# A change to a kernel

A Trainium2 kernel in raw Bass for eight cores. Each change is traced through the code before it is run; then its result is given, and at the end why.

## The inputs

From the reference program:

~~~python
D_MODEL = 1024
BATCH = 16
SEQ = 4096
DEPTH = 1
CHUNK = 128
SG_HEADS = 8
SG_WIDTH = D_MODEL
SG_HEAD_DIM = SG_WIDTH // SG_HEADS
CV_WIDTH = D_MODEL
CV_K = 31
FFN_DIM = 2816
FFN_K = 3
EPS = 1e-6
IN_COLS = 2 * SG_WIDTH + 2 * CV_WIDTH + 2 * D_MODEL
def setup_inputs(seed: int = 0) -> dict:
    key = jax.random.key(seed)
    ks = jax.random.split(key, 20)
    f32 = jnp.float32
    L, D = DEPTH, D_MODEL
    def nrm(k, shape, scale):
        return jax.random.normal(k, shape, f32) * scale
    return {
        "x": jax.random.normal(ks[0], (BATCH, SEQ, D), f32),
        "norm1_g": 1.0 + nrm(ks[1], (L, D), 0.02),
        "w_in": nrm(ks[2], (L, D, IN_COLS), D ** -0.5),
        "sg_ln_g": 1.0 + nrm(ks[3], (L, SG_WIDTH), 0.02),
        "sg_ln_b": nrm(ks[4], (L, SG_WIDTH), 0.02),
        "sg_w": nrm(ks[5], (L, SG_HEADS, CHUNK, CHUNK), CHUNK ** -0.5),
        "sg_b": 1.0 + nrm(ks[6], (L, SG_HEADS, CHUNK), 0.1),
        "w_a_out": nrm(ks[7], (L, SG_WIDTH, D), SG_WIDTH ** -0.5),
        "cv_dw_w": nrm(ks[8], (L, CV_K, CV_WIDTH), CV_K ** -0.5),
        "cv_dw_b": nrm(ks[9], (L, CV_WIDTH), 0.02),
        "cv_ln_g": 1.0 + nrm(ks[10], (L, CV_WIDTH), 0.02),
        "cv_ln_b": nrm(ks[11], (L, CV_WIDTH), 0.02),
        "w_b_out": nrm(ks[12], (L, CV_WIDTH, D), CV_WIDTH ** -0.5),
        "w_o": nrm(ks[13], (L, D, D), D ** -0.5),
        "norm2_g": 1.0 + nrm(ks[14], (L, D), 0.02),
        "w_up": nrm(ks[15], (L, D, 2 * FFN_DIM), D ** -0.5),
        "ffn_dw_w": nrm(ks[16], (L, FFN_K, FFN_DIM), FFN_K ** -0.5),
        "ffn_dw_b": nrm(ks[17], (L, FFN_DIM), 0.02),
        "w_down": nrm(ks[18], (L, FFN_DIM, D), FFN_DIM ** -0.5),
        "final_g": 1.0 + nrm(ks[19], (D,), 0.02),
    }
~~~

## The kernel

This version passes the check below. Parts that the changes do not touch are left out, as marked.

~~~python
import numpy as np
from contextlib import ExitStack
import concourse.bass as bass
import concourse.mybir as mybir
from concourse.bass_utils import run_bass_kernel_spmd
F32 = mybir.dt.float32
BF16 = mybir.dt.bfloat16
AF = mybir.ActivationFunctionType
ALU = mybir.AluOpType
D = 1024
SEQ = 4096
NSEQ = 2
T = 512
NT = SEQ // T
NK = NSEQ * NT
# ... lines 16 to 21 left out
OUT = 98
NWQ = 42
NWIN = NSEQ * NWQ
HGR = OUT * (NWQ - 1) + 128
# ... lines 26 to 28 left out
GLEN = 128 * D + 256
# ... lines 30 to 44 left out
class Banks:
    def __init__(self):
        self.at = {}
        self.fills = [0] * 8
        self.turn = 0
    def rotate(self, key, nbank):
        b = self.turn % nbank
        self.turn = (b + 1) % nbank
        self.put(key, b)
# ... lines 54 to 78 stand in the diff
            for n in CONV_IN.get(16 * k + s, ()):
                P.rotate(("cv", n), 8)
        for hd in range(8):
            P.rotate(("u", k, hd), 8)
            if hd >= 2:
                P.rotate(("mix", k, hd - 2), 8)
            for n in CONV_IN.get(16 * k + 8 + hd, ()):
                P.rotate(("cv", n), 8)
        for hd in range(6, 8):
            P.rotate(("mix", k, hd), 8)
    for k in range(NK):
        for ob in range(8):
            P.rotate(("ga", k, ob), 6)
            P.rotate(("gb", k, ob), 6)
            P.rotate(("ya", k, ob), 6)
            if k == 0 and ob < 2:
                for j in (2 * ob, 2 * ob + 1):
                    P.put(("cbt", 0, j, 0), 6)
# ... lines 97 to 105 stand in the diff
            if k + 1 < NK and idx in WO_CBT:
                P.put(("cbt", k + 1, WO_CBT[idx], 0), 6)
                P.put(("cbt", k + 1, WO_CBT[idx], 1), 7)
    for k in range(NK):
        for fb in range(NFB):
# ... lines 111 to 119 stand in the diff
NRING = 9
UP_LAST = {}
for _c in range(5):
    UP_LAST[2 * _c] = ("gB", 4 * _c + 3)
    UP_LAST[2 * _c + 1] = ("val", 4 * _c + 3)
UP_LAST[10] = ("val", NFB - 1)
# ... lines 126 to 128 left out
    at = {}
# ... lines 130 to 144 left out
    return at
def build_nc():
    nc = bass.Bass("TRN2", target_bir_lowering=False)
    dt_in = lambda name, shape: nc.dram_tensor(name, shape, F32, kind="ExternalInput")
    x_d = dt_in("x", [NSEQ, SEQ, D])
    wm = dt_in("wm", [18, 128, 8 * T])
# ... lines 151 to 157 stand in the diff
    nTs = nc.dram_tensor("nTs", [NK, 128, 8 * T], BF16, kind="Internal")
    yaps = nc.dram_tensor("yaps", [NK, 128, 8 * T], BF16, kind="Internal")
    hgs = nc.dram_tensor("hgs", [NSEQ, HGR, D], BF16, kind="Internal")
    tapb = nc.dram_tensor("tapb", [128, GLEN // 128], BF16, kind="Internal")
    cvs = nc.dram_tensor("cvs", [8, OUT, NWIN, 128], F32, kind="Internal")
    hs = nc.dram_tensor("hs", [NSEQ, SEQ, D], F32, kind="Internal")
    n2s = nc.dram_tensor("n2s", [NSEQ, D, SEQ + 2], BF16, kind="Internal")
    wcb = nc.dram_tensor("wcb", [10, 128, 8 * T], BF16, kind="Internal")
    wupb = nc.dram_tensor("wupb", [11, 128, 8 * T], BF16, kind="Internal")
    wdnb = nc.dram_tensor("wdnb", [2, 128, NFB * T], BF16, kind="Internal")
    P = plan_banks()
    R = plan_ring()
    SB0 = 16512
    with ExitStack() as es:
        def at(name, shape, off, dt=F32):
# ... lines 173 to 179 stand in the diff
        ss = at("ss", [128, 8], 1280); ms = at("ms", [128, 8], 1312); rstd = at("rstd", [128, 8], 1344)
        bst = at("bst", [128, 4, 2, 6], 1376); mv = at("mv", [128, 4, 2], 1568)
        vr = at("vr", [128, 4], 1600); vrs = at("vrs", [128, 4], 1632)
        bst2 = at("bst2", [128, 4, 2, 6], 1664); mv2 = at("mv2", [128, 4, 2], 1856)
        vr2 = at("vr2", [128, 4], 1888); vrs2 = at("vrs2", [128, 4], 1920)
        xt = [at("xt%d" % i, [128, 6, NWIN], 12288 + 1024 * i, BF16) for i in range(4)]
        wsT = at("wsT", [128, D], 2048, BF16)
        Bh = at("Bh", [128, 8, 128], 4096)
# ... lines 188 to 193 stand in the diff
        junk1 = at("junk1", [128, D], 65536, BF16)
        xa = [at("xa%d" % i, [128, 4, D], 100352 + 16384 * i) for i in range(2)]
        wag = [at("wag%d" % i, [128, 8, T], 133120 + 8192 * i, BF16) for i in range(4)]
        zer = at("zer", [128, D], 174080, BF16)
        vbuf = [at("vbuf%d" % i, [128, D], 32768 + 4096 * i) for i in range(2)]
        vhat = at("vhat", [128, 4096], 40960, BF16)
        yapo = at("yapo", [128, 8, T], 49152, BF16)
        ut = [at("ut%d" % i, [128, T], 57344 + 2048 * i) for i in range(3)]
        t1 = [at("t1_%d" % i, [128, T], 63488 + 2048 * i) for i in range(2)]
# ... lines 203 to 209 left out
        xc = at("xc", [128, 4, D], 40960)
        merged = at("merged", [128, 8, T], 57344, BF16)
        n2r = at("n2r", [128, 4096], 65536, BF16)
        n2T = at("n2T", [128, 8, T], 73728, BF16)
        gat = [at("gat%d" % i, [128, T], 90112 + 2048 * i) for i in range(2)]
        gbt = [at("gbt%d" % i, [128, T], 94208 + 2048 * i) for i in range(2)]
        junk2 = at("junk2", [128, D], 98304, BF16)
        cvo = at("cvo", [128, 4, D], 174080)
        cboT = at("cboT", [128, 8, T], 190464, BF16)
        b_rep = at("b_rep", [128, D], 198656)
        cbr = [at("cbr%d" % i, [128, D], 202752 + 2048 * i, BF16) for i in range(2)]
        mat = [at("mat%d" % i, [128, T], 206848 + 2048 * i) for i in range(2)]
        ring = [at("ring%d" % i, [128, 8, T], 100352 + 8192 * i, BF16) for i in range(NRING)]
        n2w = [at("n2w%d" % i, [128, 8, N2W + 2], 174080 + 8256 * i, BF16) for i in range(2)]
        fin = at("fin", [128, 4, D], 190592)
        xd = [at("xd%d" % i, [128, 4, D], (16384, 57344)[i]) for i in range(2)]
        act = at("act", [128, NFB * T], 32768, BF16)
        junk3 = at("junk3", [128, D], 55296, BF16)
# ... lines 228 to 240 stand in the diff
        wuv_ld = [sem("wuv_ld%d" % i) for i in range(4)]
        wc_ld = [sem("wc_ld%d" % i) for i in range(10)]
        vec_ld = sem("vec_ld")
        sgb_ld = sem("sgb_ld")
        rep_ld = sem("rep_ld")
        brp_ld = sem("brp_ld")
# ... lines 247 to 250 left out
        nt_st = [sem("nt_st%d" % i) for i in range(2)]
# ... lines 252 to 262 left out
        prep = [sem("prep%d" % i) for i in range(8)]
        r_ld = [sem("r_ld%d" % i) for i in range(NRING)]
        n2_ld = [sem("n2_ld%d" % i) for i in range(2)]
        xd_ld = [sem("xd_ld%d" % i) for i in range(2)]
        out_st = sem("out_st")
        cst_ok = sem("cst_ok")
# ... lines 269 to 276 stand in the diff
        vg_ok = sem("vg_ok")
        vbs_ok = sem("vbs_ok"); vmv_ok = sem("vmv_ok")
        vst_ok = sem("vst_ok")
        vrs_ok = sem("vrs_ok")
        vh_ok = sem("vh_ok")
        ug_ok = sem("ug_ok")
# ... lines 283 to 297 left out
        ns2_d = sem("ns2_d"); ns2_a = sem("ns2_a")
        n2_a = sem("n2_a")
# ... lines 300 to 309 left out
        def rep_row(r):
            return bass.AP(reps_d, r * D, [[0, 128], [1, D]])
# ... lines 312 to 316 left out
                    t = T * i + 128 * j + 127 - p
                    w, m = divmod(t, OUT)
                    n = min(m + 1, 128 - p)
                    yield p, n, j, ((OUT - 1 - m) * NWIN + q * NWQ + w) * 128
                    p += n
        CVO_N = [len(list(cvo_pieces(k))) for k in range(NK)]
# ... lines 323 to 328 stand in the diff
            e.dma_start(out=Bh[:].rearrange("p h i -> p (h i)"), in_=rep_row(4)).then_inc(sgb_ld, 16)
# ... lines 330 to 337 stand in the diff
                e.dma_start(out=nT[k % 2][:].rearrange("p b t -> p (b t)"), in_=nTs.ap()[k]).then_inc(nt_ld[k % 2], 16)
            def load_wc(i):
                e.wait_ge(prep[i % 8], 16 * (i // 8 + 1))
                e.dma_start(out=wc[i][:].rearrange("p b c -> p (b c)"), in_=wcb.ap()[i]).then_inc(wc_ld[i], 16)
            def load_xw(c, q):
                src = bass.AP(hgs, q * HGR * D + c * 128, [[D, 128], [OUT * D, NWQ], [1, 128]])
                e.dma_start(out=xw[c % 2][:, q * NWQ:(q + 1) * NWQ, :], in_=src).then_inc(xw_ld[c % 2], 16)
# ... lines 345 to 352 stand in the diff
            b, u = P[("a", NK - 2, 7)]
            e.wait_ge(full[b], u)
            load_nT(0, 0)
            def load_yapc(k):
                e.wait_ge(ya_st, 16 * (k + 1))
                e.dma_start(out=yapc[:].rearrange("p b t -> p (b t)"), in_=yaps.ap()[k]).then_inc(ya_ld, 16)
# ... lines 359 to 370 left out
            for k in range(NK):
                for s in range(16):
                    for n in CONV_IN.get(16 * k + s, ()):
# ... lines 374 to 385 left out
                if k == 13:
                    e.wait_ge(cv_st, 16 * 8)
                    load_cvo(e, 0)
                    e.dma_start(out=b_rep[:], in_=rep_row(2)).then_inc(brp_ld, 16)
                    e.dma_start(out=g_rep[:], in_=rep_row(1)).then_inc(brp_ld, 16)
# ... lines 391 to 399 left out
                if k == 13:
# ... lines 401 to 403 left out
                    e.dma_start(out=fg_rep[:], in_=rep_row(3)).then_inc(fg_ld, 16)
# ... lines 405 to 411 left out
            for k in range(NK - 1):
# ... lines 413 to 423 left out
                e.wait_ge(ns2_d, 2 * (k + 1))
                e.wait_ge(ns2_a, 2 * (k + 1))
                e.wait_ge(h_st, 16 * (k + 1))
                e.dma_start(out=xc[:], in_=rows_of(x_d, q, i)).then_inc(xc_ld, 16)
            def load_n2w(k):
# ... lines 429 to 431 left out
                src = n2s.ap()[q].rearrange("(cb p) t -> p cb t", p=128)[:, :, i * T:i * T + N2W]
                e.dma_start(out=n2w[k % 2][:, :, 0:N2W], in_=src).then_inc(n2_ld[k % 2], 16)
# ... lines 434 to 479 left out
                        load_ring(("dn", k, half, part))
            e.wait_ge(out_st, 16 * (NK + 3))
        def load_cvo(e, k):
            for p, n, j, off in cvo_pieces(k):
                src = bass.AP(cvs, off, [[NWIN * 128, n], [OUT * NWIN * 128, 8], [1, 128]])
                e.dma_start(out=cvo[p:p + n, j, :].rearrange("p (c d) -> p c d", c=8), in_=src).then_inc(cvo_ld, 16)
# ... lines 486 to 498 stand in the diff
            for i, blk in ((0, G), (1, A)):
                e.dma_start(out=flat(wag[i]), in_=wm.ap()[blk]).then_inc(wag_ld[i], 16)
            def rms_pow(c0, cnt, n, done):
# ... lines 502 to 509 stand in the diff
                if i >= 8:
                    e.wait_ge(prep[i % 8], 16 * (i // 8))
                e.dma_start(out=wcb.ap()[i], in_=wm.ap()[WC[i]]).then_inc(prep[i % 8], 16)
            rms_pow(0, ms_ok, 1, rs_ok)
            e.wait_ge(wag_ld[1], 16)
            for i, blk in ((2, G + 1), (3, A + 1)):
# ... lines 516 to 518 left out
            for k in range(NK):
                q, i = TILES[k]
                if k == 0:
                    rms_pow(0, ms_ok, 2, rs_ok)
# ... lines 523 to 537 left out
                if k + 2 < NK:
                    rms_pow(0, ms_ok, k + 3, rs_ok)
# ... lines 540 to 542 left out
            def yap(k, hd):
# ... lines 544 to 551 left out
                e.tensor_tensor(out=yapo[:, hd, :], in0=t1[hd % 2][:], in1=ut[hd % 3][:], op=ALU.mult).then_inc(yap_ok, 1)
# ... lines 553 to 555 left out
            for k in range(NK):
                for s in range(16):
# ... lines 558 to 565 left out
                    for n in CONV_IN.get(16 * k + s, ()):
# ... lines 567 to 582 left out
            def store_n2(k):
                q, i = TILES[k]
                e.wait_ge(n2_a, 8 * (k + 1))
                dst = n2s.ap()[q].rearrange("(cb p) t -> p cb t", p=128)[:, :, 1 + i * T:1 + (i + 1) * T]
                e.dma_start(out=dst, in_=n2T[:]).then_inc(n2_st, 16)
# ... lines 588 to 608 left out
                    e.dma_start(out=rows_of(out_d, q, i), in_=fin[:]).then_inc(out_st, 16)
                else:
                    for j in range(4):
                        e.wait_ge(fin_ok, 4 * k + j + 1)
                        e.dma_start(out=out_d.ap()[q, i * T + 128 * j:i * T + 128 * (j + 1), :], in_=fin[:, j, :]).then_inc(out_st, 16)
        def act_program(e):
# ... lines 615 to 643 stand in the diff
                    b, u = P[("g", k, s)]
                    e.wait_ge(full[b], u)
                    if n >= 4:
                        e.wait_ge(hg_ok, n - 3)
                    e.activation(out=sg[n % 4][:], in_=pbs[b][:], func=AF.Sigmoid).then_inc(sig_ok, 1)
                    if k == 0 and 2 <= s <= 3:
                        if s == 2:
                            e.wait_ge(x_ld[1], 16)
# ... lines 652 to 660 stand in the diff
                        square1(k + 2, s - 4)
            def store_yap(k):
                e.wait_ge(yap_ok, 8 * (k + 1))
                e.dma_start(out=yaps.ap()[k], in_=yapo[:].rearrange("p b t -> p (b t)")).then_inc(ya_st, 16)
            def turn(slot):
                for n in CONV_IN.get(slot, ()):
# ... lines 667 to 672 left out
                    e.activation(out=xt[n % 4][:, 0:nch, :], in_=xw[c % 2][:, :, ch:ch + nch].rearrange("p w c -> p c w"),
                                 func=AF.Copy).then_inc(xt_ok, 1)
            for k in range(NK):
                for s in range(8):
# ... lines 677 to 682 left out
                    e.activation(out=vbuf[j % 2][:, half * T:(half + 1) * T], in_=pbs[b][:],
# ... lines 684 to 686 left out
                for hd in range(8):
# ... lines 688 to 697 left out
                    e.activation(out=ut[hd % 3][:], in_=pbs[b][:], func=AF.Gelu_apprx_tanh).then_inc(ug_ok, 1)
# ... lines 699 to 704 left out
            def evac_cb(k, j):
# ... lines 706 to 710 left out
                e.activation(out=cboT[:, 0:4, j * 128:(j + 1) * 128], in_=pbs[b][:].rearrange("p (a b) -> p a b", a=4),
                             func=AF.Copy).then_inc(ct_a, 1)
            def square2(k, j):
                e.wait_ge(h_ok, 8 * k + 4 + j + 1)
                if 4 * k + j:
                    e.wait_ge(sq2_ok, 4 * k + j)
                e.activation(out=junk2[:], in_=xc[:, j, :], func=AF.Square, accum_out=ss[:, 4 + j:5 + j]).then_inc(sq2_ok, 1)
# ... lines 718 to 733 stand in the diff
            for k in range(NK):
                for ob in range(8):
                    n = 8 * k + ob
                    b, u = P[("ga", k, ob)]
                    e.wait_ge(full[b], u)
                    if n >= 2:
                        e.wait_ge(ma_ok, n - 1)
                    e.activation(out=gat[ob % 2][:], in_=pbs[b][:], func=AF.Sigmoid).then_inc(ga_ok, 1)
# ... lines 742 to 745 left out
                    e.activation(out=gbt[ob % 2][:], in_=pbs[b][:], func=AF.Sigmoid).then_inc(gb_ok, 1)
                    if k == 0 and ob < 2:
                        evac_cb(0, 2 * ob)
                        evac_cb(0, 2 * ob + 1)
                        if ob == 0:
                            silu(0, 2)
                            silu(0, 3)
# ... lines 753 to 761 stand in the diff
                    evac_cb(k + 1, 0)
                    silu(k + 1, 2)
                    evac_cb(k + 1, 1)
                    silu(k + 1, 3)
                    evac_cb(k + 1, 2)
                    evac_cb(k + 1, 3)
# ... lines 768 to 780 left out
            for k in range(NK):
                for fb in range(NFB):
# ... lines 783 to 790 left out
                        e.wait_ge(mg_ok, 8 * NK)
                    e.activation(out=gs[n % 3][:, 0:HN], in_=pbs[b][:, 0:HN], func=AF.Copy).then_inc(gA_ok, 1)
                    b, u = P[("gB", k, fb)]
                    e.wait_ge(full[b], u)
                    e.activation(out=gs[n % 3][:, HN:N2W], in_=pbs[b][:, 0:HN], func=AF.Copy).then_inc(gB_ok, 1)
                    if fb >= 1:
# ... lines 797 to 805 stand in the diff
            for j in range(4):
                square3(NK - 1, j)
        def dve_program(e):
            def meansq(c0, cnt, n, done):
# ... lines 810 to 837 stand in the diff
                    half, j = divmod(s, 4)
                    b, u = P[("a", k, s)]
                    e.wait_ge(full[b], u)
                    e.wait_ge(sig_ok, n + 1)
                    if s == 0 and k >= 2:
                        e.wait_ge(hg_st[k % 2], 16 * (k // 2))
                    e.tensor_tensor(out=hgr[k % 2][:, j, half * T:(half + 1) * T], in0=pbs[b][:], in1=sg[n % 4][:],
# ... lines 845 to 854 stand in the diff
                    e.wait_ge(sgb_ld, 16)
                    for hd in range(8):
                        b, u = P[("rows", hd // 4)]
                        e.wait_ge(full[b], u)
                        hh = hd % 4
                        e.scalar_tensor_tensor(out=Bh[:, hd, :], in0=pbs[b][:, hh * 128:(hh + 1) * 128], scalar=sgl_b(hd),
                                               in1=Bh[:, hd, :], op0=ALU.mult, op1=ALU.add).then_inc(bh_ok, 1)
# ... lines 862 to 870 left out
            def ln_b(k, j):
                if k == 0 and j == 0:
                    e.wait_ge(brp_ld, 32)
                e.scalar_tensor_tensor(out=cvo[:, j, :], in0=cvo[:, j, :], scalar=mv2[:, j, 0:1], in1=g_rep[:], op0=ALU.subtract,
                                       op1=ALU.mult).then_inc(ln1_ok, 1)
                e.wait_ge(ln1_ok, 4 * k + j + 1)
                e.wait_ge(lrs_ok, 4 * k + j + 1)
                e.scalar_tensor_tensor(out=cvo[:, j, :], in0=cvo[:, j, :], scalar=vrs2[:, j:j + 1], in1=b_rep[:], op0=ALU.mult,
                                       op1=ALU.add).then_inc(ln2_ok, 1)
            def vhat_row(k, j):
# ... lines 881 to 887 left out
                e.tensor_scalar(out=vhat[:, j * D:(j + 1) * D], in0=vbuf[j % 2][:], scalar1=mv[:, j, 0:1],
                                scalar2=vrs[:, j:j + 1], op0=ALU.subtract, op1=ALU.mult).then_inc(vh_ok, 1)
            def mixed(k, hd):
# ... lines 891 to 898 left out
                e.scalar_tensor_tensor(out=t1[hd % 2][:].rearrange("p (a b) -> p a b", a=4),
                                       in0=pbs[b][:].rearrange("p (a b) -> p a b", a=4), scalar=sgl_g(hd), in1=bh_bc,
                                       op0=ALU.mult, op1=ALU.add).then_inc(t1_ok, 1)
            def conv_out(n):
# ... lines 903 to 910 left out
                e.tensor_tensor(out=stage[0:OUT, :, ch:ch + nch].rearrange("p w c -> p c w"),
                                in0=pbs[b][0:OUT, 0:nch * NWIN].rearrange("p (c w) -> p c w", c=nch),
                                in1=bass.AP(brep, c * 128 + ch, [[D, OUT], [1, nch], [0, NWIN]]),
                                op=ALU.add).then_inc(cv_ok, 1)
            for k in range(NK):
                for s in range(16):
# ... lines 917 to 936 left out
                    for n in CONV_IN.get(16 * k + s, ()):
# ... lines 938 to 940 left out
            def gate_b(k, ob):
# ... lines 942 to 945 left out
                e.tensor_tensor(out=gbt[ob % 2][:], in0=pbs[b][:], in1=gbt[ob % 2][:], op=ALU.mult).then_inc(mb_ok, 1)
# ... lines 947 to 954 left out
            def evac_cb(k, j):
                b, u = P[("cbt", k, j, 1)]
                e.wait_ge(full[b], u)
                if k >= 1 and j == 0:
                    b2, u2 = P[("yb", k - 1, 7)]
                    e.wait_ge(full[b2], u2)
                e.tensor_copy(out=cboT[:, 4:8, j * 128:(j + 1) * 128], in_=pbs[b][:].rearrange("p (a b) -> p a b", a=4)).then_inc(ct_d, 1)
# ... lines 962 to 969 stand in the diff
                for ob in range(8):
                    n = 8 * k + ob
                    b, u = P[("ya", k, ob)]
                    e.wait_ge(full[b], u)
                    e.wait_ge(ga_ok, n + 1)
                    if n >= 2:
                        e.wait_ge(mg_ok, n - 1)
                    e.tensor_tensor(out=mat[ob % 2][:], in0=pbs[b][:], in1=gat[ob % 2][:], op=ALU.mult).then_inc(ma_ok, 1)
# ... lines 978 to 996 left out
                for idx in range(8):
# ... lines 998 to 1000 left out
                    e.tensor_tensor(out=xc[:, j, half * T:(half + 1) * T], in0=pbs[b][:], in1=xc[:, j, half * T:(half + 1) * T],
# ... lines 1002 to 1005 left out
            def final_rows(k, j):
# ... lines 1007 to 1011 left out
                e.scalar_tensor_tensor(out=fin[:, j, :], in0=xd[k % 2][:, j, :], scalar=rstd[:, j:j + 1], in1=fg_rep[:],
                                       op0=ALU.mult, op1=ALU.mult).then_inc(fin_ok, 1)
            def activated(k, fb):
# ... lines 1015 to 1023 left out
                if n == 8:
                    e.wait_ge(h_st, 16 * NK)
                    e.wait_ge(ns2_a, 2 * NK)
                e.tensor_tensor(out=act[:, fb * T:(fb + 1) * T], in0=pbs[b][:], in1=ge[n % 2][:], op=ALU.mult).then_inc(av_ok, 1)
            for k in range(NK):
                for fb in range(NFB):
# ... lines 1030 to 1034 left out
                    e.tensor_scalar(out=c3[:], in0=g3[:, 1:T + 1], scalar1=ftap(fb, 1), scalar2=ftap(fb, 3), op0=ALU.mult,
                                    op1=ALU.add).then_inc(c1_ok, 1)
                    e.wait_ge(c1_ok, 3 * n + 1)
                    e.scalar_tensor_tensor(out=c3[:], in0=g3[:, 0:T], scalar=ftap(fb, 0), in1=c3[:], op0=ALU.mult,
                                           op1=ALU.add).then_inc(c1_ok, 1)
                    e.wait_ge(c1_ok, 3 * n + 2)
                    e.scalar_tensor_tensor(out=c3[:], in0=g3[:, 2:T + 2], scalar=ftap(fb, 2), in1=c3[:], op0=ALU.mult,
# ... lines 1042 to 1054 left out
                for idx in range(8):
# ... lines 1056 to 1058 left out
                    e.tensor_tensor(out=xt[:, j, half * T:(half + 1) * T], in0=pbs[b][:], in1=xt[:, j, half * T:(half + 1) * T],
                                    op=ALU.add).then_inc(o_ok, 1)
            meansq(0, sq3_ok, 4 * NK, ms3_ok)
            for j in range(4):
                final_rows(NK - 1, j)
        freed = {}
# ... lines 1065 to 1073 stand in the diff
                mark(("a", k, s), hg_ok, n)
                mark(("v", k, s), vg_ok, n)
                mark(("u", k, s), ug_ok, n)
                mark(("mix", k, s), t1_ok, n)
                mark(("ga", k, s), ga_ok, n)
                mark(("gb", k, s), gb_ok, n)
                mark(("ya", k, s), ma_ok, n)
                mark(("yb", k, s), mb_ok, n)
                mark(("wo", k, s), h_ok, n)
                mark(("dn", k, s), o_ok, n)
            for j in range(4):
                mark(("cbt", k, j, 0), ct_a, 4 * k + j + 1)
                mark(("cbt", k, j, 1), ct_d, 4 * k + j + 1)
            for fb in range(NFB):
                mark(("gA", k, fb), gA_ok, NFB * k + fb + 1)
                mark(("gB", k, fb), gB_ok, NFB * k + fb + 1)
                mark(("val", k, fb), av_ok, NFB * k + fb + 1)
        for g4 in range(2):
            mark(("rows", g4), bh_ok, 4 * g4 + 4)
        for n in range(NGRP):
            mark(("cv", n), cv_ok, n + 1)
        def pe_program(e):
            def take(key):
                b, u = P[key]
                if u > 1:
# ... lines 1099 to 1124 stand in the diff
                    if k == 0 and j == 0:
                        e.wait_ge(wag_ld[2 * half], 16)
                    group(("g", k, s), lhs, lambda kb: wag[2 * half][:, kb, :])
# ... lines 1128 to 1138 stand in the diff
                        b = take(("rows", g4))
                        e.matmul(pbs[b][:], lhsT=ones[:], rhs=wsT[:, g4 * T:(g4 + 1) * T], start=True, stop=True).then_inc(full[b], 1)
            def conv(slot):
                for n in CONV_IN.get(slot, ()):
                    c, sub, ch, nch = conv_of(n)
                    e.wait_ge(xt_ok, n + 1)
                    if n % 6 == 0:
                        e.wait_ge(tp_ld[sub % 3], 16 * (sub // 3 + 1))
                    b = take(("cv", n))
                    for i in range(nch):
                        lc = ch + i - 32 * (sub % 4)
                        op = e.matmul(pbs[b][:, i * NWIN:(i + 1) * NWIN], lhsT=toep[sub % 3][:, lc * 128:(lc + 1) * 128],
                                      rhs=xt[n % 4][:, i, :], start=True, stop=True)
                    op.then_inc(full[b], 1)
            def mix(k, hd):
                b = take(("mix", k, hd))
                if hd == 0:
                    e.wait_ge(vh_ok, 4 * (k + 1))
                for j in range(4):
                    op = e.matmul(pbs[b][:, j * 128:(j + 1) * 128], lhsT=vhat[:, j * D + hd * 128:j * D + (hd + 1) * 128],
                                  rhs=wsT[:, hd * 128:(hd + 1) * 128], start=True, stop=True)
                op.then_inc(full[b], 1)
            for k in range(NK):
                nt = nT[k % 2]
# ... lines 1163 to 1179 left out
            def cb_T(k, j):
                e.wait_ge(cb_ok, 4 * k + j + 1)
                for hf in range(2):
                    b = take(("cbt", k, j, hf))
                    for i in range(4):
                        kb = 4 * hf + i
                        op = e.matmul(pbs[b][:, i * 128:(i + 1) * 128], lhsT=cbr[j % 2][:, kb * 128:(kb + 1) * 128], rhs=flip[:],
# ... lines 1187 to 1197 left out
            for k in range(NK):
                nt = nT[k % 2]
                e.wait_ge(nt_ld[k % 2], 16 * (NK // 2 + k // 2 + 1))
                for ob in range(8):
# ... lines 1202 to 1206 left out
                    group(("gb", k, ob), col(1, ob), lambda kb: nt[:, kb, :])
                    if ob == 0:
                        e.wait_ge(ya_ld, 16 * (k + 1))
                    group(("ya", k, ob), col(2, ob), lambda kb: yapc[:, kb, :])
                    if k == 0 and ob < 2:
                        cb_T(0, 2 * ob)
# ... lines 1213 to 1223 stand in the diff
                    if k == 0 and j == 0:
                        e.wait_ge(wc_ld[8 + half], 16)
                    b = take(("wo", k, idx))
                    for kb in range(8):
                        if idx == 0:
                            e.wait_ge(mg_ok, 8 * k + kb + 1)
                        op = e.matmul(pbs[b][:], lhsT=merged[:, kb, j * 128:(j + 1) * 128], rhs=wc[8 + half][:, kb, :],
# ... lines 1231 to 1238 left out
            for k in range(NK):
                nw = n2w[k % 2]
                e.wait_ge(n2_ld[k % 2], 16 * (k // 2 + 1))
                for fb in range(NFB):
                    c4, i = divmod(fb, 4)
                    wg = block(("up", k, 2 * c4))
                    gcol = lambda kb: wg[:, kb, i * 128:(i + 1) * 128]
                    group(("gA", k, fb), gcol, lambda kb: nw[:, kb, 0:HN], HN)
                    group(("gB", k, fb), gcol, lambda kb: nw[:, kb, HN:N2W], HN)
                    if c4 < 5:
                        wv = block(("up", k, 2 * c4 + 1))
                        vcol = lambda kb: wv[:, kb, i * 128:(i + 1) * 128]
# ... lines 1251 to 1261 stand in the diff
                        for j in range(4):
                            if part == 0:
                                take(("dn", k, 4 * half + j))
                            b, u = P[("dn", k, 4 * half + j)]
                            for kk in range(nkb):
                                fb = kb0 + kk
                                if half == 0 and j == 0:
                                    e.wait_ge(av_ok, NFB * k + fb + 1)
                                op = e.matmul(pbs[b][:], lhsT=act[:, fb * T + j * 128:fb * T + (j + 1) * 128], rhs=ws[:, kk, :],
# ... lines 1271 to 1282 left out
def blocks(w, n):
    return w.reshape(8, 128, n, T).transpose(2, 1, 0, 3).reshape(n, 128, 8 * T)
def kernel(x, norm1_g, w_in, sg_ln_g, sg_ln_b, sg_w, sg_b, w_a_out, cv_dw_w, cv_dw_b,
           cv_ln_g, cv_ln_b, w_b_out, w_o, norm2_g, w_up, ffn_dw_w, ffn_dw_b, w_down, final_g):
    n = 8
    f = lambda a: np.ascontiguousarray(np.asarray(a, dtype=np.float32))
    x = f(x)
    wm = np.concatenate([blocks(f(w_in)[0], 12), blocks(f(w_a_out)[0], 2), blocks(f(w_b_out)[0], 2), blocks(f(w_o)[0], 2)])
    wu = f(w_up)[0]
    wg, wv = wu[:, 0:FFN], wu[:, FFN:2 * FFN]
    order = [m[:, c * T:(c + 1) * T] for c in range(5) for m in (wg, wv)] + [wg[:, 5 * T:FFN], wv[:, 5 * T:FFN]]
    wup = blocks(np.concatenate(order, axis=1), 11)
    wdn = f(w_down)[0].reshape(NFB, 128, 2, T).transpose(2, 1, 0, 3).reshape(2, 128, NFB * T)
# ... lines 1296 to 1302 stand in the diff
    shared = dict(wm=f(wm), wup=f(wup), wdn=f(wdn), cols=f(cols), reps=f(reps), sgwT=f(sgwT),
                  taps=taps.reshape(128, GLEN // 128))
    if "nc" not in _NC_CACHE:
        _NC_CACHE["nc"] = build_nc()
    nc = _NC_CACHE["nc"]
    in_maps = [dict(shared, x=x[NSEQ * c:NSEQ * (c + 1)]) for c in range(n)]
    res = run_bass_kernel_spmd(nc, in_maps, core_ids=list(range(n)))
    return np.concatenate([np.asarray(r["out"]) for r in res.results], axis=0).astype(np.float32)
~~~

## The check

Each version is built for the chip and then run in the instruction-level simulator with its race detector on. The run must end, and the outputs must be finite and agree with the reference within bounds. A version can fail by a data race, a semaphore race, a deadlock, NaN or inf, wrong values, a read of memory that it has not written, or a refusal by the build. The simulator fills memory that was never written with NaN and refuses most reads of bytes that still belong to an earlier tile.

## Change 1, to the kernel above

~~~diff
--- before.py
+++ after.py
@@ -54,25 +54,16 @@
     def put(self, key, b):
         self.fills[b] += 1
         self.at[key] = (b, self.fills[b])
-T1_FIRST = {5: (0, 1, 2), 6: (3, 4, 5), 7: (6, 7)}
-T1_LATER = {3: (0, 1), 4: (2, 3), 5: (4, 5), 6: (6, 7)}
-def t1_after(k, s):
-    return (T1_LATER if k else T1_FIRST).get(s, ())
 WO_CBT = {0: 0, 2: 1, 4: 2, 6: 3}
 def plan_banks():
     P = Banks()
-    for kb in range(8):
-        P.put(("t1", 0, kb), 6 + kb % 2)
     for k in range(NK):
         for s in range(8):
-            P.rotate(("g", k, s), 6)
-            P.rotate(("a", k, s), 6)
-            if k + 1 < NK:
-                for kb in t1_after(k, s):
-                    P.put(("t1", k + 1, kb), 6 + kb % 2)
+            P.rotate(("g", k, s), 8)
+            P.rotate(("a", k, s), 8)
         if k == 1:
             for g4 in range(2):
-                P.rotate(("rows", g4), 6)
+                P.rotate(("rows", g4), 8)
     for k in range(NK):
         for s in range(8):
             P.rotate(("v", k, s), 8)
@@ -97,9 +88,6 @@
                     P.put(("cbt", 0, j, 1), 7)
             if ob >= 1:
                 P.rotate(("yb", k, ob - 1), 6)
-            if k >= 1 and 3 <= ob <= 6:
-                for kb in (2 * ob - 6, 2 * ob - 5):
-                    P.put(("t2", k - 1, kb), 6 + kb % 2)
         P.rotate(("yb", k, 7), 6)
         for idx in range(8):
             P.rotate(("wo", k, idx), 6)
@@ -111,9 +99,6 @@
             P.rotate(("gA", k, fb), 8)
             P.rotate(("gB", k, fb), 8)
             P.rotate(("val", k, fb), 8)
-            if k == 0 and 3 <= fb <= 6:
-                for kb in (2 * fb - 6, 2 * fb - 5):
-                    P.rotate(("t2", NK - 1, kb), 8)
         for idx in range(8):
             P.rotate(("dn", k, idx), 8)
     return P.at
@@ -151,7 +136,7 @@
     wup = dt_in("wup", [11, 128, 8 * T])
     wdn = dt_in("wdn", [2, 128, NFB * T])
     cols_d = dt_in("cols", [128, 32 + 4 * NFB])
-    reps_d = dt_in("reps", [5, D])
+    reps_d = dt_in("reps", [6, D])
     sgwT = dt_in("sgwT", [128, D])
     taps = dt_in("taps", [128, GLEN // 128])
     out_d = nc.dram_tensor("out", [NSEQ, SEQ, D], F32, kind="ExternalOutput")
@@ -173,7 +158,7 @@
             return nc.alloc_sbuf_tensor_at(name, shape, dt, offset=SB0 + off)
         def sem(name):
             return es.enter_context(nc.semaphore(name))
-        ident = at("ident", [128, 128], 0, BF16); flip = at("flip", [128, 128], 256, BF16)
+        flip = at("flip", [128, 128], 256, BF16)
         ones = at("ones", [128, 128], 512, BF16)
         cols = at("cols_s", [128, 32 + 4 * NFB], 768)
         mhalf = at("mhalf", [128, 4], 1248)
@@ -188,6 +173,7 @@
         brep = at("brep", [128, D], 8192); fg_rep = at("fg_rep", [128, D], 8192)
         g_rep = at("g_rep", [128, D], 12288)
         nT = [at("nT%d" % i, [128, 8, T], 16384 + 8192 * i, BF16) for i in range(2)]
+        n1rep = at("n1rep", [128, D], 12288)
         n_t = at("n_t", [128, 4096], 32768, BF16)
         hgr = [at("hgr%d" % i, [128, 4, D], 40960 + 8192 * i, BF16) for i in range(2)]
         sg = [at("sg%d" % i, [128, T], 57344 + 2048 * i) for i in range(4)]
@@ -228,13 +214,11 @@
         gs = [at("gs%d" % i, [128, N2W], 81920 + 2080 * i) for i in range(3)]
         c1 = [at("c1_%d" % i, [128, T], 88160 + 2048 * i) for i in range(3)]
         ge = [at("ge%d" % i, [128, T], 94304 + 2048 * i) for i in range(2)]
-        n1_g = lambda kb: cols[:, kb:kb + 1]
         n2_g = lambda kb: cols[:, 8 + kb:9 + kb]
         sgl_g = lambda hd: cols[:, 16 + hd:17 + hd]
         sgl_b = lambda hd: cols[:, 24 + hd:25 + hd]
         ftap = lambda fb, i: cols[:, 32 + 4 * fb + i:33 + 4 * fb + i]
         pbs = [es.enter_context(nc.psum_tensor("pb%d" % i, [128, T], F32)) for i in range(8)]
-        ptrs = [pb.bitcast(BF16) for pb in pbs]
         full = [sem("full%d" % b) for b in range(8)]
         x_ld = [sem("x_ld%d" % i) for i in range(2)]
         wag_ld = [sem("wag_ld%d" % i) for i in range(4)]
@@ -269,8 +253,10 @@
         sq_ok = sem("sq_ok")
         ms_ok = sem("ms_ok")
         rs_ok = sem("rs_ok")
-        ns_d = sem("ns_d"); ns_a = sem("ns_a")
-        nt_d = sem("nt_d"); nt_a = sem("nt_a")
+        ns_d = sem("ns_d")
+        t1_ld = [sem("t1_ld%d" % i) for i in range(2)]
+        n1_ld = sem("n1_ld")
+        t2_ld = sem("t2_ld")
         sig_ok = sem("sig_ok")
         hg_ok = sem("hg_ok")
         bh_ok = sem("bh_ok")
@@ -323,6 +309,7 @@
         CVO_SUM = [16 * sum(CVO_N[:k + 1]) for k in range(NK)]
         def sp_program(e):
             e.dma_start(out=xa[0][:], in_=rows_of(x_d, 0, 0)).then_inc(x_ld[0], 16)
+            e.dma_start(out=n1rep[:], in_=rep_row(5)).then_inc(n1_ld, 16)
             e.dma_start(out=cols[:], in_=cols_d.ap()).then_inc(vec_ld, 16)
             e.wait_ge(wag_ld[0], 16)
             e.dma_start(out=xa[1][:], in_=rows_of(x_d, 0, 1)).then_inc(x_ld[1], 16)
@@ -330,8 +317,7 @@
             e.dma_start(out=brep[:], in_=rep_row(0)).then_inc(rep_ld, 16)
             for k in range(2, NK):
                 q, i = TILES[k]
-                e.wait_ge(ns_d, 2 * (k - 1))
-                e.wait_ge(ns_a, 2 * (k - 1))
+                e.wait_ge(ns_d, 4 * (k - 1))
                 e.dma_start(out=xa[k % 2][:], in_=rows_of(x_d, q, i)).then_inc(x_ld[k % 2], 16)
             def load_nT(k, fill):
                 e.wait_ge(nt_st[k % 2], 16 * (NK // 2))
@@ -345,8 +331,7 @@
             def load_toep(n):
                 e.dma_start(out=toep[n % 3][:], in_=bass.AP(tapb, n * 4096, [[1, 128], [1, 4096]])).then_inc(tp_ld[n % 3], 16)
             e.wait_ge(z_st, 128)
-            e.wait_ge(ns_d, 2 * NK)
-            e.wait_ge(ns_a, 2 * NK)
+            e.wait_ge(ns_d, 4 * NK)
             e.wait_ge(hg_st[0], 16 * (NT // 2))
             e.wait_ge(hg_st[1], 16 * (NT // 2))
             load_xw(0, 0)
@@ -486,13 +471,10 @@
         def pool_program(e):
             flat = lambda t: t[:].rearrange("p b c -> p (b c)")
             e.memset(mhalf[:], -0.5).then_inc(cst_ok, 1)
-            e.memset(ident[:], 0.0).then_inc(cst_ok, 1)
             e.memset(flip[:], 0.0).then_inc(cst_ok, 1)
             e.memset(ones[:], 1.0).then_inc(cst_ok, 1)
             e.memset(zer[:], 0.0).then_inc(cst_ok, 1)
-            e.wait_ge(cst_ok, 5)
-            e.affine_select(out=ident[:], in_=ident[:], pattern=[[-1, 128]], compare_op=ALU.not_equal, fill=1.0,
-                            base=0, channel_multiplier=1).then_inc(cst_ok, 1)
+            e.wait_ge(cst_ok, 4)
             e.affine_select(out=flip[:], in_=flip[:], pattern=[[1, 128]], compare_op=ALU.not_equal, fill=1.0,
                             base=-127, channel_multiplier=1).then_inc(cst_ok, 1)
             e.wait_ge(x_ld[0], 16)
@@ -502,8 +484,7 @@
                 e.wait_ge(cnt, n)
                 e.tensor_tensor(out=rstd[:, c0:c0 + 4], in0=ms[:, c0:c0 + 4], in1=mhalf[:], op=ALU.pow).then_inc(done, 1)
             def store_nT(k):
-                e.wait_ge(nt_d, 4 * (k + 1))
-                e.wait_ge(nt_a, 4 * (k + 1))
+                e.wait_ge(t1_ld[k % 2], 64 * (k // 2 + 1))
                 e.dma_start(out=nTs.ap()[k], in_=nT[k % 2][:].rearrange("p b t -> p (b t)")).then_inc(nt_st[k % 2], 16)
             WC = (GA, GB, YA, YB, GA + 1, GB + 1, YA + 1, YB + 1, WO, WO + 1)
             def cast_wc(i):
@@ -615,29 +596,22 @@
             def square1(k, j):
                 if 4 * k + j:
                     e.wait_ge(sq_ok, 4 * k + j)
+                if j == 0 and k >= 1:
+                    e.wait_ge(ms_ok, k)
                 e.activation(out=junk1[:], in_=xa[k % 2][:, j, :], func=AF.Square, accum_out=ss[:, j:j + 1]).then_inc(sq_ok, 1)
-            def scale1(k):
-                e.wait_ge(rs_ok, k + 1)
-                if k >= 1:
-                    b, u = P[("t1", k - 1, 7)]
-                    e.wait_ge(full[b], u)
-                for j in (1, 3):
-                    e.activation(out=n_t[:, j * D:(j + 1) * D], in_=xa[k % 2][:, j, :], func=AF.Copy,
-                                 scale=rstd[:, j:j + 1]).then_inc(ns_a, 1)
-            def evac1(k, kbs):
-                for kb in kbs:
-                    if kb % 2 == 0:
-                        b, u = P[("t1", k, kb)]
-                        e.wait_ge(full[b], u)
-                        if kb == 0 and k >= 2:
-                            e.wait_ge(nt_st[k % 2], 16 * (k // 2))
-                        e.activation(out=nT[k % 2][:, kb, :], in_=ptrs[b][:, 0:T], func=AF.Copy, scale=n1_g(kb)).then_inc(nt_a, 1)
+            def turn1(k, j):
+                e.wait_ge(ns_d, 4 * k + j + 1)
+                if j == 0 and k >= 2:
+                    e.wait_ge(nt_st[k % 2], 16 * (k // 2))
+                    b, u = P[("a", k - 2, 7)]
+                    e.wait_ge(full[b], u)
+                e.dma_start_transpose(out=nT[k % 2][:, :, j * 128:(j + 1) * 128],
+                                      in_=n_t[:, j * D:(j + 1) * D]).then_inc(t1_ld[k % 2], 16)
             e.wait_ge(x_ld[0], 16)
             for j in range(4):
                 square1(0, j)
-            scale1(0)
-            e.wait_ge(vec_ld, 16)
-            evac1(0, range(8))
+            for j in range(4):
+                turn1(0, j)
             for k in range(NK):
                 for s in range(8):
                     n = 8 * k + s
@@ -652,9 +626,12 @@
                         square1(1, 2 * s - 4)
                         square1(1, 2 * s - 3)
                     if k + 1 < NK:
-                        if s == (0 if k else 4):
-                            scale1(k + 1)
-                        evac1(k + 1, t1_after(k, s))
+                        if k == 0 and s >= 5:
+                            turn1(1, s - 5)
+                        if k >= 1 and 1 <= s <= 4:
+                            turn1(k + 1, s - 1)
+                    if k == 0 and s == 7:
+                        turn1(1, 3)
                     if k + 2 < NK and s >= 4:
                         if s == 4:
                             e.wait_ge(x_ld[k % 2], 16 * ((k + 2) // 2 + 1))
@@ -718,16 +695,21 @@
             def scale2(k, j):
                 e.wait_ge(rs2_ok, k + 1)
                 if k >= 1:
-                    b, u = P[("t2", k - 1, 7)]
-                    e.wait_ge(full[b], u)
+                    e.wait_ge(t2_ld, 64 * k)
                 e.activation(out=n2r[:, j * D:(j + 1) * D], in_=xc[:, j, :], func=AF.Copy,
                              scale=rstd[:, 4 + j:5 + j]).then_inc(ns2_a, 1)
-            def evac2(k, kb):
-                b, u = P[("t2", k, kb)]
-                e.wait_ge(full[b], u)
-                if k >= 1 and kb == 0:
+            def turn2(k):
+                e.wait_ge(ns2_d, 2 * (k + 1))
+                e.wait_ge(ns2_a, 2 * (k + 1))
+                if k >= 1:
                     e.wait_ge(n2_st, 16 * k)
-                e.activation(out=n2T[:, kb, :], in_=ptrs[b][:, 0:T], func=AF.Copy, scale=n2_g(kb)).then_inc(n2_a, 1)
+                for j in range(4):
+                    e.dma_start_transpose(out=n2T[:, :, j * 128:(j + 1) * 128],
+                                          in_=n2r[:, j * D:(j + 1) * D]).then_inc(t2_ld, 16)
+            def gain2(k, kb):
+                if kb == 0:
+                    e.wait_ge(t2_ld, 64 * (k + 1))
+                e.activation(out=n2T[:, kb, :], in_=n2T[:, kb, :], func=AF.Copy, scale=n2_g(kb)).then_inc(n2_a, 1)
             silu(0, 0)
             silu(0, 1)
             store_yap(NK - 1)
@@ -753,9 +735,11 @@
                     if k >= 1:
                         if ob < 2:
                             scale2(k - 1, 2 * ob + 1)
-                        if 3 <= ob <= 6:
-                            evac2(k - 1, 2 * ob - 6)
-                            evac2(k - 1, 2 * ob - 5)
+                        if ob == 2:
+                            turn2(k - 1)
+                        if ob >= 4:
+                            gain2(k - 1, 2 * ob - 8)
+                            gain2(k - 1, 2 * ob - 7)
                 if k + 1 < NK:
                     silu(k + 1, 0)
                     silu(k + 1, 1)
@@ -797,9 +781,11 @@
                         gelu_gate(n - 1)
                     if k == 0 and fb < 2:
                         scale2(NK - 1, 2 * fb + 1)
-                    if k == 0 and 3 <= fb <= 6:
-                        evac2(NK - 1, 2 * fb - 6)
-                        evac2(NK - 1, 2 * fb - 5)
+                    if k == 0 and fb == 2:
+                        turn2(NK - 1)
+                    if k == 0 and 6 <= fb <= 9:
+                        gain2(NK - 1, 2 * fb - 12)
+                        gain2(NK - 1, 2 * fb - 11)
                     if k >= 1 and 3 <= fb <= 6:
                         square3(k - 1, fb - 3)
                 gelu_gate(NFB * k + NFB - 1)
@@ -810,28 +796,19 @@
                 e.wait_ge(cnt, n)
                 e.tensor_scalar(out=ms[:, c0:c0 + 4], in0=ss[:, c0:c0 + 4], scalar1=1.0 / D, scalar2=EPS, op0=ALU.mult,
                                 op1=ALU.add).then_inc(done, 1)
-            def scale1(k):
-                e.wait_ge(rs_ok, k + 1)
-                if k >= 1:
-                    b, u = P[("t1", k - 1, 7)]
-                    e.wait_ge(full[b], u)
-                for j in (0, 2):
-                    e.tensor_scalar(out=n_t[:, j * D:(j + 1) * D], in0=xa[k % 2][:, j, :], scalar1=rstd[:, j:j + 1],
-                                    scalar2=None, op0=ALU.mult).then_inc(ns_d, 1)
-            def evac1(k, kbs):
-                for kb in kbs:
-                    if kb % 2 == 1:
-                        b, u = P[("t1", k, kb)]
-                        e.wait_ge(full[b], u)
-                        if kb == 1 and k >= 2:
-                            e.wait_ge(nt_st[k % 2], 16 * (k // 2))
-                        e.tensor_scalar(out=nT[k % 2][:, kb, :], in0=ptrs[b][:, 0:T], scalar1=n1_g(kb), scalar2=None,
-                                        op0=ALU.mult).then_inc(nt_d, 1)
+            def row1(k, j):
+                if j == 0:
+                    e.wait_ge(rs_ok, k + 1)
+                    if k >= 1:
+                        e.wait_ge(t1_ld[(k - 1) % 2], 64 * ((k - 1) // 2 + 1))
+                e.scalar_tensor_tensor(out=n_t[:, j * D:(j + 1) * D], in0=xa[k % 2][:, j, :], scalar=rstd[:, j:j + 1],
+                                       in1=n1rep[:], op0=ALU.mult, op1=ALU.mult).then_inc(ns_d, 1)
             meansq(0, sq_ok, 4, ms_ok)
             e.wait_ge(x_ld[0], 16)
-            scale1(0)
+            e.wait_ge(n1_ld, 16)
+            for j in range(4):
+                row1(0, j)
             e.wait_ge(vec_ld, 16)
-            evac1(0, range(8))
             for k in range(NK):
                 for s in range(8):
                     n = 8 * k + s
@@ -845,10 +822,8 @@
                                     op=ALU.mult).then_inc(hg_ok, 1)
                     if k == 0 and s == 3:
                         meansq(0, sq_ok, 8, ms_ok)
-                    if k + 1 < NK:
-                        if s == (0 if k else 4):
-                            scale1(k + 1)
-                        evac1(k + 1, t1_after(k, s))
+                    if k + 1 < NK and 0 <= s - (0 if k else 4) < 4:
+                        row1(k + 1, s - (0 if k else 4))
                     if k + 2 < NK and s == 7:
                         meansq(0, sq_ok, 4 * (k + 3), ms_ok)
                 if k == 1:
@@ -962,8 +937,7 @@
             def scale2(k, j):
                 e.wait_ge(rs2_ok, k + 1)
                 if k >= 1:
-                    b, u = P[("t2", k - 1, 7)]
-                    e.wait_ge(full[b], u)
+                    e.wait_ge(t2_ld, 64 * k)
                 e.tensor_scalar(out=n2r[:, j * D:(j + 1) * D], in0=xc[:, j, :], scalar1=rstd[:, 4 + j:5 + j],
                                 scalar2=None, op0=ALU.mult).then_inc(ns2_d, 1)
             for k in range(NK):
@@ -1065,9 +1039,6 @@
         def mark(key, s, v):
             freed[P[key]] = (s, v)
         for k in range(NK):
-            for kb in range(8):
-                mark(("t1", k, kb), (nt_a, nt_d)[kb % 2], 4 * k + kb // 2 + 1)
-                mark(("t2", k, kb), n2_a, 8 * k + kb + 1)
             for s in range(8):
                 n = 8 * k + s + 1
                 mark(("g", k, s), sig_ok, n)
@@ -1099,26 +1070,15 @@
                     s, v = freed[(b, u - 1)]
                     e.wait_ge(s, v)
                 return b
-            def rows_T(tag, k, kbs, src):
-                for kb in kbs:
-                    b = take((tag, k, kb))
-                    for j in range(4):
-                        op = e.transpose(out=ptrs[b][:, j * 128:(j + 1) * 128],
-                                         in_=src[:, j * D + kb * 128:j * D + (kb + 1) * 128], identity=ident[:])
-                    op.then_inc(full[b], 1)
             def group(key, lhs, rhs, n=T):
                 b = take(key)
                 for kb in range(8):
                     op = e.matmul(pbs[b][:, 0:n], lhsT=lhs(kb), rhs=rhs(kb), start=(kb == 0), stop=(kb == 7))
                 op.then_inc(full[b], 1)
-            e.wait_ge(cst_ok, 7)
-            e.wait_ge(ns_d, 2)
-            e.wait_ge(ns_a, 2)
-            rows_T("t1", 0, range(8), n_t)
+            e.wait_ge(cst_ok, 5)
             for k in range(NK):
                 nt = nT[k % 2]
-                e.wait_ge(nt_d, 4 * (k + 1))
-                e.wait_ge(nt_a, 4 * (k + 1))
+                e.wait_ge(t1_ld[k % 2], 64 * (k // 2 + 1))
                 for s in range(8):
                     half, j = divmod(s, 4)
                     lhs = lambda kb: nt[:, kb, j * 128:(j + 1) * 128]
@@ -1128,11 +1088,6 @@
                     if k == 0 and j == 0:
                         e.wait_ge(wag_ld[2 * half + 1], 16)
                     group(("a", k, s), lhs, lambda kb: wag[2 * half + 1][:, kb, :])
-                    if k + 1 < NK and t1_after(k, s):
-                        if 0 in t1_after(k, s):
-                            e.wait_ge(ns_d, 2 * (k + 2))
-                            e.wait_ge(ns_a, 2 * (k + 2))
-                        rows_T("t1", k + 1, t1_after(k, s), n_t)
                 if k == 1:
                     e.wait_ge(ws_ld, 16)
                     for g4 in range(2):
@@ -1213,11 +1168,6 @@
                         cb_T(0, 2 * ob + 1)
                     if ob >= 1:
                         yb(k, ob - 1)
-                    if k >= 1 and 3 <= ob <= 6:
-                        if ob == 3:
-                            e.wait_ge(ns2_d, 2 * k)
-                            e.wait_ge(ns2_a, 2 * k)
-                        rows_T("t2", k - 1, (2 * ob - 6, 2 * ob - 5), n2r)
                 yb(k, 7)
                 for idx in range(8):
                     half, j = divmod(idx, 4)
@@ -1251,11 +1201,6 @@
                     else:
                         vcol = lambda kb: wg[:, kb, 256 + i * 128:256 + (i + 1) * 128]
                     group(("val", k, fb), vcol, lambda kb: nw[:, kb, 1:T + 1])
-                    if k == 0 and 3 <= fb <= 6:
-                        if fb == 3:
-                            e.wait_ge(ns2_d, 2 * NK)
-                            e.wait_ge(ns2_a, 2 * NK)
-                        rows_T("t2", NK - 1, (2 * fb - 6, 2 * fb - 5), n2r)
                 for half in range(2):
                     for part, (kb0, nkb) in enumerate(DNP):
                         ws = block(("dn", k, half, part))
@@ -1296,7 +1241,7 @@
     col = lambda a: f(a).reshape(8, 128).T
     ft = np.concatenate([f(ffn_dw_w)[0], f(ffn_dw_b)], axis=0).reshape(4, NFB, 128).transpose(2, 1, 0).reshape(128, 4 * NFB)
     cols = np.concatenate([col(norm1_g), col(norm2_g), col(sg_ln_g), col(sg_ln_b), ft], axis=1)
-    reps = np.stack([f(cv_dw_b).reshape(D), f(cv_ln_g).reshape(D), f(cv_ln_b).reshape(D), f(final_g), f(sg_b).reshape(D)])
+    reps = np.stack([f(cv_dw_b).reshape(D), f(cv_ln_g).reshape(D), f(cv_ln_b).reshape(D), f(final_g), f(sg_b).reshape(D), f(norm1_g).reshape(D)])
     sgwT = f(sg_w)[0].transpose(2, 0, 1).reshape(128, D)
     taps = np.zeros(GLEN, np.float32)
     taps[0:128 * D].reshape(D, 128)[:, OUT - 1:OUT + 30] = f(cv_dw_w)[0].T
~~~

### Trace

1. Hunks in order.
- Bank plan: t1 and t2 fills go; g, a and rows rotate over 8 banks instead of 6.
- `reps_d` grows to 6 rows. `ident` and `ptrs` go. `n1rep` [128, 1024] fp32 is placed at 12288.
- Semaphores: `ns_a`, `nt_d`, `nt_a` go; `t1_ld[2]`, `n1_ld`, `t2_ld` come.
- SP: loads `n1rep`; the `ns_d` thresholds become multiples of 4.
- Pool: one memset and one affine_select fewer; `store_nT` waits `t1_ld`.
- ACT: `scale1`/`evac1` become `turn1` (DMA transposes); `evac2` becomes `turn2` plus an in-place `gain2`; `square1` gains a `ms_ok` wait; the `vec_ld` wait goes.
- DVE: `row1` writes all four rows of n_t with the norm1 gain; `scale2` waits `t2_ld`.
- `mark` and PE: transposes and their waits go; `cst_ok` 7 becomes 5. Host: `reps` gets norm1_g.

2. Is `n1rep` on top of live data? It covers 12288 to 16384. Bh ends at 8192, brep at 12288, and nT starts at 16384. `xt` (12288 up) and `g_rep` share its bytes. xt writes follow `xw_ld`; the SP issues the xw loads after `e.wait_ge(ns_d, 4 * NK)` = 64, which counts all of the row1 reads. g_rep is loaded at k == 13 of the conv pass, later still. DVE waits `n1_ld` 16 before row1(0,0). Row 5 of reps exists on both sides. Closed.

3. Constants. Memsets of mhalf, flip, ones, zer give 4; `e.wait_ge(cst_ok, 4)`; flip's select gives 5; PE waits 5. The printed cb_T uses `flip`, and no printed line still uses `ident`. A cst_ok wait in left-out lines cannot be read.

4. row1 against n_t. For k = 1, j = 0 it waits rs_ok 2 and `t1_ld[0]` >= 64, all four transposes of tile 0. For k = 15 it waits `t1_ld[0]` >= 64*8 = 512, tile 14. So n_t is overwritten only after the DMAs have read it. Operands xa and n1rep both start at partition 0 in SBUF, and the scalar rstd is [128,1]; legal.

5. turn1 against nT. For k = 2, j = 0: ns_d >= 9, `nt_st[0]` >= 16 (tile 0 stored), full of ("a", 0, 7) (PE's last read of nT[0]). j = 1..3 follow those waits on ACT. For k = 15: ns_d >= 61, `nt_st[1]` >= 112, ("a", 13, 7). PE then waits t1_ld[1] >= 512. Closed for both readers.

6. Can a partial count pass? The Trainium skill warns that two DMAs sharing a semaphore can reach a partial threshold together. Here four DMAs of 16 make 64, and every wait is for the whole group. Could the next group on t1_ld[0] start early? turn1(2,0) needs Pool's store of tile 0 (which waited 64), PE's a(0,7) (which waited 64), and ns_d 9, reached only after DVE passed its row1(1,0) wait. No waiter on the old value remains.

7. Does the schedule of ACT and DVE close a cycle? k = 0: squares of tile 1 run at s = 2, 3; meansq at DVE s = 3; row1(1,0..3) at s = 4..7; turn1 j = 0, 1, 2 at s = 5, 6, 7 and j = 3 also at s = 7. At s = 7 row1(1,3) needs only hg of s = 7, whose sigmoid ACT has already issued. k = 1: row1(2,s) at s = 0..3, turn1(2,s-1) at s = 1..4. row1(2,0) waits t1_ld[1] >= 64, issued during k = 0. Last trip k = 14 has the same shape; k = 15 does none. No cycle in the printed lines.

8. Statistics. square1(1,0) overwrites ss after ms_ok 1; square1(2,0) after ms_ok 2, which DVE gives at k = 0, s = 3. meansq for tile k+2 comes at s = 7, after row1(k+1,0) waited rs_ok k+2, so Pool has read the old ms. The pow that overwrites rstd waits that meansq, behind row1(k+1,3) on VectorE's strict FIFO. xa: the SP waits 4*(k-1), tile k-2 fully read; its squares precede through sq_ok, ms_ok, rs_ok. Closed.

9. n_t shares 32768 to 40960 with vbuf. Who orders ACT's first vbuf write after the tile 15 transposes now that evac1's full wait is gone? The write reads the bank of ("v", 0, 0), filled by PE after it waited t1_ld[1] 512 in k = 15. That closes it.

10. ACT lost `e.wait_ge(vec_ld, 16)`, yet gain2 reads cols. DVE still waits vec_ld before its loop, and then gives hg_ok; ACT waits `hg_ok, n - 3` from n = 4. Ordered long before gain2.

11. Second norm. turn2(0) runs at k = 1, ob = 2: ns2_d 2, ns2_a 2, then four DMAs to t2_ld 64. gain2 at ob = 4..7 covers kb 0..7. turn2(15) runs at fb = 2 of k = 0; gain2 at fb = 6..9 gives 2*6-12 = 0 up to 7. n2T reuse waits n2_st 16*k. scale2(k) waits t2_ld 64*k on both engines, and turn2(k) increments only after both engines' scale2(k). The exact slot of DVE's scale2 is left out; the old PE demanded ns2_d at ob 3 and now ACT does at ob 2, after its own sigmoids of ob 2.

12. xd[1] (57344 to 73728) covers n2r. Its load wait is left out, but n2_a now follows t2_ld, so an n2_a or n2_st wait still implies that n2r has been read.

13. Transpose legality. Input [128, 1024] bf16 SBUF, output [128, 8, 128] bf16 SBUF. The skill asks HWDGE, 2-byte dtype, partitions a multiple of 16, SBUF destination, 32-byte alignment: ACT queue, BF16, 128, and offsets 16512 + multiples of 256 (16512 = 32*516). Layout wanted is nT[p, kb, t] = n[t, kb*128+p], natural for a transposed 1024 x 128 split in blocks of 128; the skill does not state the builder's 3-D form. The corruption hazard concerns two streams; every printed transpose is issued from ACT, one stream. No remote writes are printed.

14. Banks. The first g, a use banks 0, 1 and so on to 7, then reuse through sig_ok and hg_ok marks. Rows are taken after k = 1 and freed by bh_ok. cbt keeps 6 and 7: successive fills wait ct_a or ct_d of the previous one. PE issues in plan order, so full counts match. No P key of t1 or t2 survives in the printed code.

15. Values. The gain enters in fp32 before a single bf16 rounding; gain2 repeats evac2's arithmetic from a bf16 transpose. No shift beyond bf16 rounding.

16. No fault was found. The riskiest new access is the nT overwrite by turn1, closed by `b, u = P[("a", k - 2, 7)]` with nt_st. Remaining doubt lies in the 3-D transpose form and left-out waits. Forecast: it passes.

Verdict before the run: it passes the check (chance of passing: 77 in 100).

### Result

The version passed the check. It also gave the right result on a Trainium2 chip.

## Why change 1 passed

A near version failed with a data race:

~~~text
RaceCondition: Single-core race (core 0)
WRITE(ss_47) without proper synchronization with prior op READ(ss_47) which is DVE instruction #10, but this WRITE is only synchronized with DVE instructions through #6.
Prior Instruction I-8761 : DVE TensorScalarPtr out=[dt.float32@ms_48_set:[[8, 128], [1, 4]]] in=[dt.float32@ss_47_set:[[8, 128], [1, 4]], 0.0009765625, 0.000001] op0=AluOpType.mult reverse0=False op1=AluOpType.add reverse1=False apply_transpose=False is_tensor_scalar_addr=False is_scalar_tensor_tensor=False is_tensor_tensor_scan=False negate_second_output=False  update:S[ms_ok]++1
[cut]
~~~

From that version to this one:

~~~diff
--- before.py
+++ after.py
@@ -597,4 +597,6 @@
                 if 4 * k + j:
                     e.wait_ge(sq_ok, 4 * k + j)
+                if j == 0 and k >= 1:
+                    e.wait_ge(ms_ok, k)
                 e.activation(out=junk1[:], in_=xa[k % 2][:, j, :], func=AF.Square, accum_out=ss[:, j:j + 1]).then_inc(sq_ok, 1)
             def turn1(k, j):
~~~

The weakest place is `ss`. ACT's `square1` refills it and DVE's `meansq` reads it.

The old ACT `scale1(1)` ran at `s == 4` of `k == 0`, before `square1(2, 0)`, and waited `rs_ok` 2. Pool gives that count after the second `meansq`, so it protected `ss`. Change 1 removes it, and `turn1(1, 0)` comes only at `s == 5`.

`e.wait_ge(ms_ok, k)` replaces it: for `square1(2, 0)` it asks for `ms_ok` 2. No cycle forms, because that `meansq` waits only `sq_ok` 8, issued at `s` 2 and 3.

The near version lacks only this wait. Counting DVE instructions from 1 gives the first `meansq`, four `row1`, then the `hg_ok` products for s 0 to 3 as #6 to #9, and `meansq(0, sq_ok, 8, ms_ok)` as #10. ACT's sigmoid at n = 4 waits `e.wait_ge(hg_ok, n - 3)`, that is 1, which is #6. The message says exactly that. Its printed part does not name the writer, but at s = 5 the sigmoid already waits `hg_ok` 2, which is #7, so only `square1(2, 0)` at s = 4 fits.

For later tiles, `turn1(k + 1, 0)` waits `ns_d`, which follows `rs_ok`, before the squares. The deciding rule comes from the code and the message: a rewrite of what another engine reads must wait for the reader's completion count, or for a count that can only come after that completion, as `rs_ok` 2 did in the old `scale1`.

The trace in hindsight. The forecast was right. Step 8 decided it: "square1(2,0) after ms_ok 2, which DVE gives at k = 0, s = 3" is the order whose absence made the near version race. The trace did not say that the removed `scale1` had given this order, and step 16 ranked the `nT` overwrite as the riskier access.



Steps 2, 9 and 12 rest partly on left-out waits for `xt`, `vbuf` and `xd`, and step 11 on the left-out place of DVE's `scale2`. Step 13 left the builder's 3-D transpose form open; the pass in the check and the right result on the chip settle it for this case.

To carry over. When a change removes or delays an instruction whose wait also ordered a later write on its engine, as `scale1` did for `ss`, look for another wait that still covers every trip, above all the first, where the schedule differs.
